# Two-layer sequence trunk with recurrent mixers and seven-product gated feed-forward blocks

A Trainium2 kernel in Tile, and a series of changes to it. Each change is traced through the code, then its result is given.

The kernel runs 1024 tokens in two halves of 512 through two layers, each a sequence mixer followed by a gated feed-forward block; layer 1's mixer is `mlstm`, taken in four chunks of 128 tokens per half. Most products are three TensorE matmuls on float32r high and low parts, accumulated in PSUM tiles of one bank each (tags `mm` and `aux`, four slots each). Class `Ffn` forms its products from sums and differences of operand blocks and parks intermediates in DRAM tiles such as `d_s`, `d_p` and `d_y`. Main generators are traced by `run`, which steps side generators between their yields, while weights arrive in the order of `W.src`. Tile's tracked dependencies order the engines, and the SBUF tiles of `unit` and `small` share 30 slots of tag `u` and 13 of tag `s`.

## The inputs

The reference program's inputs, by name, type and shape:

~~~text
x: float32 [1, 1024, 1024]
pre_mix_g: float32 [2, 1024]
post_mix_g: float32 [2, 1024]
pre_ffn_g: float32 [2, 1024]
post_ffn_g: float32 [2, 1024]
ab_w_in: float32 [1, 1024, 2048]
ab_b_in: float32 [1, 2048]
conf_conv_w: float32 [1, 31, 512]
conf_conv_b: float32 [1, 512]
conf_ln_g: float32 [1, 512]
conf_ln_b: float32 [1, 512]
lru_conv_w: float32 [1, 4, 512]
lru_conv_b: float32 [1, 512]
lru_w_a: float32 [1, 8, 64, 64]
lru_b_a: float32 [1, 8, 64]
lru_w_x: float32 [1, 8, 64, 64]
lru_b_x: float32 [1, 8, 64]
lru_lambda: float32 [1, 512]
ab_w_out: float32 [1, 1024, 1024]
ml_w_in: float32 [1, 1024, 3088]
ml_b_in: float32 [1, 3088]
ml_head_g: float32 [1, 1024]
ml_w_out: float32 [1, 1024, 1024]
ffn_w_gate: float32 [2, 1024, 2816]
ffn_w_up: float32 [2, 1024, 2816]
ffn_w_down: float32 [2, 2816, 1024]
~~~

## The kernel

This version passes the check below. Parts that the changes do not touch are left out, as marked.

~~~python
from contextlib import ExitStack
import concourse.bass as bass
import concourse.tile as tile
from concourse import mybir
from concourse.masks import make_identity
from concourse._compat import with_exitstack
F32 = mybir.dt.float32
F32R = mybir.dt.float32r
BF16 = mybir.dt.bfloat16
AF = mybir.ActivationFunctionType
OP = mybir.AluOpType
P = 128
D = 1024
S = 1024
T = 512
NT = 4
KB = 8
EPS = 1e-6
NFF = 22
CK = 31
RK = 4
NEG = -1.0e30
PACE_A = 1.2
PACE_B = 1.2
PACE_M = 1.0
VEC = {}
# ... lines 27 to 32 left out
NV = _n
@with_exitstack
def trunk(ctx: ExitStack, tc: tile.TileContext, x, w_in, w_out, w_gate, w_up, w_down,
          m_in, m_v, m_g, m_out, lru_w, vecs, post_mix, post_ffn, v_bias, out):
    nc = tc.nc
    cp = ctx.enter_context(tc.tile_pool(name="cp", bufs=1))
    wp = ctx.enter_context(tc.tile_pool(name="wp", bufs=4))
    up = ctx.enter_context(tc.tile_pool(name="up", bufs=1))
    sp = ctx.enter_context(tc.tile_pool(name="sp", bufs=2))
    dp = ctx.enter_context(tc.tile_pool(name="dp", bufs=1, space=bass.MemoryType.DRAM))
    pp = ctx.enter_context(tc.tile_pool(name="pp", bufs=4, space=bass.MemoryType.PSUM))
    NU = 30
    NS = 13
    def unit(shape, dt=F32, name="u"):
        return up.tile(shape, dt, tag="u", name=name, bufs=NU)
    def small(shape, name):
        return up.tile(shape, F32, tag="s", name=name, bufs=NS)
    def ps_main(name):
        return pp.tile([P, T], F32, tag="mm", name=name, bufs=4)
    def ps_aux(shape, name):
        return pp.tile(shape, F32, tag="aux", name=name, bufs=4)
    vec = cp.tile([P, NV], F32, tag="vec", name="vec")
    def V(name, i=0, n=1):
        o = VEC[name][0] + i
        return vec[:, o:o + n]
    ident = cp.tile([P, P], F32, tag="ident", name="ident")
    make_identity(nc, ident)
    half = cp.tile([P, 8], F32, tag="half", name="half")
    nc.gpsimd.memset(half, -0.5)
    onesl = cp.tile([P, P], F32, tag="onesl", name="onesl")
    nc.gpsimd.memset(onesl, 1.0 / 512.0)
    mask = cp.tile([P, P], F32, tag="mask", name="mask")
# ... lines 65 to 67 left out
    epsc = cp.tile([P, 1], F32, tag="epsc", name="epsc")
    nc.gpsimd.memset(epsc, EPS)
    def raw_tile(shape, name):
        return wp.tile(shape, F32, tag="raw", name=name, bufs=5)
    def hilo(shape, name):
        return (wp.tile(shape, F32R, tag="hi", name=f"whi{name}", bufs=4),
                wp.tile(shape, F32R, tag="lo", name=f"wlo{name}", bufs=4))
    class Stream:
        def __init__(self):
            self.src = []
            self.done = []
            self.used = 0
# ... lines 80 to 98 left out
    W = Stream()
    def mm3(ps, l, r, first, last, more=False):
        kw = {"skip_group_check": True} if more else {}
        nc.tensor.matmul(ps, l[0], r[0], start=first, stop=False, **kw)
        nc.tensor.matmul(ps, l[0], r[1], start=False, stop=False, **kw)
        nc.tensor.matmul(ps, l[1], r[0], start=False, stop=last, **kw)
    def split(dst_hi, dst_lo, src):
        nc.scalar.copy(dst_hi, src)
        nc.vector.tensor_tensor(dst_lo, src, dst_hi.bitcast(F32), op=OP.subtract)
    def rstat(src, name, vector=False, junk=None):
        ss = sp.tile([P, 1], F32, tag="ss", name=f"ss{name}", bufs=4)
        if junk is None:
            junk = sp.tile([P, D], BF16, tag="junk", name=f"junk{name}", bufs=1)
# ... lines 112 to 116 left out
        v = sp.tile([P, 1], F32, tag="sv", name=f"sv{name}", bufs=4)
        nc.vector.tensor_scalar(v, ss, 1.0 / D, EPS, op0=OP.mult, op1=OP.add)
        r = sp.tile([P, 1], F32, tag="sr", name=f"sr{name}", bufs=4)
        nc.gpsimd.tensor_tensor(r, v, half[:, 0:1], op=OP.pow)
        return r
    def row(src, name):
        t = sp.tile([P, D + 16], F32, tag="row", name=name, bufs=1)
        n = src.shape[-1]
        nc.sync.dma_start(t[:, 0:n], src.partition_broadcast(P))
        return t[:, 0:n]
    def load_x(src, t, name):
        xt = unit([P, D], F32, name)
        nc.sync.dma_start(xt, src[t * P:(t + 1) * P])
        return xt
    def scaled(xt, name, vector=False):
        xn = unit([P, D], F32, f"xn{name}")
        r = rstat(xt, name, vector, xn)
# ... lines 134 to 150 left out
    def prenorm(xs, g, res, name):
        xn = []
        for t in range(NT):
            xn.append(scaled(xs[t], f"{name}{t}", t % 2 == 1))
            yield
        yield from to_feature(xn, g, res, name)
    class Out:
        def __init__(self, name):
            self.name = name
            self.y = None
            self.ready = -1
        def alloc(self):
            if self.y is None:
                self.y = [unit([P, D], F32, f"y{self.name}{t}") for t in range(NT)]
    def sandwich(o, src, dst, g_row, h, g_next, feature, wait=0):
        name = o.name
        gr = row(g_row, f"gr{name}")
        xn = []
        for t in range(NT):
            while o.ready < t:
                yield
            y = o.y[t]
            rows = slice((h * NT + t) * P, (h * NT + t + 1) * P)
            xt = load_x(src, h * NT + t, f"xr{name}{t}")
            r = rstat(y, f"p{name}{t}", t % 2 == 1)
            nc.vector.tensor_tensor(y, y, gr, op=OP.mult)
            yield
            nc.vector.scalar_tensor_tensor(xt, y, r, xt, op0=OP.mult, op1=OP.add)
            nc.sync.dma_start(dst[rows], xt)
            yield
            xn.append(scaled(xt, f"n{name}{t}"))
            yield
        for _ in range(wait):
            yield
        yield from feature(xn, g_next, f"n{name}")
    def into(res):
        return lambda xn, g, name: to_feature(xn, g, res, name)
    def sandwich_last(o, src, dst, gr, h):
        name = o.name
        for t in range(NT):
# ... lines 191 to 196 left out
            s2 = sp.tile([P, 2], F32, tag="ss2", name=f"ss2{name}{t}", bufs=2)
            for i in range(2):
                c = slice(i * T, (i + 1) * T)
                junk = sp.tile([P, D], BF16, tag="junk", name=f"junk{name}{t}{i}", bufs=1)
# ... lines 201 to 204 left out
            v = sp.tile([P, 1], F32, tag="sv", name=f"sv{name}{t}", bufs=4)
            nc.vector.tensor_scalar(v, s2[:, 0:1], s2[:, 1:2], EPS, op0=OP.add, op1=OP.add)
            r = sp.tile([P, 1], F32, tag="sr", name=f"sr{name}{t}", bufs=4)
# ... lines 208 to 214 left out
    def in_block(xT, name):
        (w,) = W.get(1)
        ps = ps_main(f"pi{name}")
        for k in range(KB):
            mm3(ps, (w[0][:, k * P:(k + 1) * P], w[1][:, k * P:(k + 1) * P]),
                (xT[k][:, 0], xT[k][:, 1]), k == 0, k == KB - 1)
        return ps
    def accum_out(o, st, b0, b1, first, last, name, by_t=False):
        np_ = (b1 - b0) // 2
        o.alloc()
# ... lines 225 to 246 left out
    def src_out(a, chunk):
        b0, b1 = chunk
        W.src += [a[dh, p] for dh in range(2) for p in range(b0 // 2, b1 // 2)]
    class Project:
        def __init__(self, yT, o, chunks):
            self.yT = yT
            self.o = o
            self.chunks = chunks
            self.us = {}
        def prep(self, i):
            for b in range(*self.chunks[i]):
                if b not in self.us:
                    u = unit([P, 2, T], F32R, f"ys{self.o.name}{b}")
                    split(u[:, 0], u[:, 1], self.yT[b])
                    self.us[b] = u
        def st(self, b, t):
            u = self.us[b]
            return (u[:, 0, t * P:(t + 1) * P], u[:, 1, t * P:(t + 1) * P])
        def run(self, before_last=None):
            self.prep(0)
            for i, c in enumerate(self.chunks):
                last = i == len(self.chunks) - 1
                if last and before_last is not None:
                    before_last()
                self.prep(i)
                yield from accum_out(self.o, self.st, *c, i == 0, last, f"{self.o.name}{c[0]}")
    HP = NFF // 2
    TT = nc.vector.tensor_tensor
    class Ffn:
        def __init__(self, l):
            self.l = l
            self.xa = []
            self.ops = {n: [] for n in ("s2", "s3", "s1", "a22", "s4")}
            self.d_x = dp.tile([KB, P, T], F32, tag=f"fx{l}", name=f"fx{l}")
            self.d_y = dp.tile([NT, P, T], F32, tag=f"fy{l}", name=f"fy{l}")
            self.d_p = dp.tile([HP, 2, P, T], F32, tag=f"fp{l}", name=f"fp{l}")
            self.d_s = {n: dp.tile([HP, P, T], F32, tag=f"f{n}{l}", name=f"f{n}{l}")
                        for n in ("a11", "a12", "a22", "s1", "s2", "s3", "s4")}
            self.d_t = {n: dp.tile([HP, P, T], F32, tag=f"f{n}{l}", name=f"f{n}{l}")
                        for n in ("t1", "t2", "t3", "t4")}
        def feature_a(self, xn, g, name):
            for k in range(KB):
                ps = ps_aux([P, T], f"pt{name}{k}")
                for t in range(NT):
                    nc.tensor.transpose(ps[:, t * P:(t + 1) * P], xn[t][:, k * P:(k + 1) * P], ident)
                u = unit([P, 2, T], F32R, f"xT{name}{k}")
                gk = V(*g(k))
                nc.scalar.activation(u[:, 0], ps, AF.Identity, scale=gk)
                f = small([P, T], f"xf{name}{k}")
                nc.scalar.activation(f, ps, AF.Identity, scale=gk)
                nc.sync.dma_start(self.d_x[k], f)
                nc.vector.scalar_tensor_tensor(u[:, 1], ps, gk, u[:, 0].bitcast(F32), op0=OP.mult,
                                               op1=OP.subtract)
                self.xa.append(u)
                yield
        def feature_b(self, xn, g, name):
            def cast(n, k, f):
                u = unit([P, 2, T], F32R, f"x{n}{name}{k}")
                split(u[:, 0], u[:, 1], f)
                self.ops[n].append(u)
            later = []
            for k in range(KB // 2):
                keep = unit([P, 2, T], F32, f"xk{name}{k}")
                b = [small([P, T], f"xb{name}{k}"), keep[:, 0]]
                a = [small([P, T], f"xa{name}{k}"), keep[:, 1]]
                for j in range(2):
                    i = k + j * (KB // 2)
                    nc.sync.dma_start(a[j], self.d_x[i])
                    ps = ps_aux([P, T], f"pt{name}{i}")
                    for t in range(NT):
                        nc.tensor.transpose(ps[:, t * P:(t + 1) * P], xn[t][:, i * P:(i + 1) * P],
                                            ident)
                    nc.scalar.activation(b[j], ps, AF.Identity, scale=V(*g(i)))
                yield
                s1 = small([P, T], f"xs{name}{k}")
                TT(s1, b[0], b[1], op=OP.add)
                TT(b[0], a[0], b[0], op=OP.subtract)
                TT(a[0], s1, a[0], op=OP.subtract)
                cast("s2", k, a[0])
                yield
                cast("s3", k, b[0])
                TT(a[1], a[1], a[0], op=OP.subtract)
                later.append((s1, b[1], a[1]))
                yield
            self.rest = self.feature_c(later, cast)
        def feature_c(self, later, cast):
            for n, key in enumerate(("s1", "a22", "s4")):
                for k, fs in enumerate(later):
                    cast(key, k, fs[n])
                yield
        def product(self, ps, w, x, first):
            for k in range(KB // 2):
                mm3(ps, (w[0][:, k * P:(k + 1) * P], w[1][:, k * P:(k + 1) * P]),
                    (x[k][:, 0], x[k][:, 1]), first and k == 0, k == KB // 2 - 1, not first)
        def phase0(self, ms):
            l = self.l
            for m in ms:
                ws = W.get(2)
                ps = []
                for i in range(2):
                    p = ps_main(f"p1{l}{m}{i}")
                    self.product(p, (ws[i][0][:, 0:T], ws[i][1][:, 0:T]), self.xa[:4], True)
                    f = small([P, T], f"p1f{l}{m}{i}")
                    nc.scalar.copy(f, p)
                    nc.sync.dma_start(self.d_p[m, i], f)
                    ps.append(p)
                    yield 2.8
                for i in range(2):
                    self.product(ps[i], (ws[i][0][:, T:], ws[i][1][:, T:]), self.xa[4:], False)
                    if i == 0:
                        sg = small([P, T], f"sg{l}{m}")
                        nc.scalar.activation(sg, ps[0], AF.Silu)
                    else:
                        TT(sg, ps[1], sg, op=OP.mult)
                        nc.sync.dma_start(self.d_s["a11"][m], sg)
                    yield 2.8
        def prep1(self, m):
# ... lines 364 to 367 left out
            for kind in range(2):
# ... lines 369 to 373 left out
                nc.sync.dma_start(rj, src[l, m + HP])
                u2 = small([P, T], f"u2{name}")
                nc.sync.dma_start(u2, self.d_p[m, kind])
                t23 = unit([P, 2, T], F32, f"t23{name}")
                t14 = unit([P, 2, T], F32, f"t14{name}")
                sub(t14[:, 0], rj[:, 0:T], ri[:, 0:T], op=OP.subtract)
                sub(t23[:, 0], rj[:, T:], t14[:, 0], op=OP.subtract)
                sub(t23[:, 1], rj[:, T:], rj[:, 0:T], op=OP.subtract)
                sub(t14[:, 1], ri[:, T:], t23[:, 0], op=OP.subtract)
                raw.append((rj, t23, t14))
                res.append({"u2": u2})
            for i, keys in ((1, ("t2", "t3")), (2, ("t1", "t4"))):
                for kind in range(2):
                    hi, lo = hilo([P, 2, T], f"{keys[0]}{l}{m}{'gu'[kind]}")
# ... lines 388 to 397 left out
        def phase1(self, ms):
            l = self.l
            ms = list(ms)
            w_next = self.prep1(ms[0])
            for _ in self.rest:
                pass
            for n, m in enumerate(ms):
                w, h11 = w_next
                u2 = [w[k]["u2"] for k in range(2)]
                u3, c21, b, c = [], [], [], []
                for k in range(2):
                    a = ps_main(f"pa{l}{m}{k}")
                    self.product(a, w[k]["t2"], self.ops["s2"], True)
                    TT(u2[k], a, u2[k], op=OP.add)
                    yield 2.8
                for k in range(2):
                    b.append(ps_main(f"pb{l}{m}{k}"))
                    self.product(b[k], w[k]["t3"], self.ops["s3"], True)
                    u3.append(small([P, T], f"u3{l}{m}{k}"))
                    TT(u3[k], b[k], u2[k], op=OP.add)
                    yield 2.8
                if n + 1 < len(ms):
                    w_next = self.prep1(ms[n + 1])
                for k in range(2):
                    c.append(ps_aux([P, T], f"pc{l}{m}{k}"))
                    self.product(c[k], w[k]["t1"], self.ops["s1"], True)
                    TT(u3[k], c[k], u3[k], op=OP.add)
                    yield 2.8
                nc.scalar.activation(u3[0], u3[0], AF.Silu)
                for k in range(2):
                    self.product(b[k], w[k]["t4"], self.ops["a22"], False)
                    c21.append(small([P, T], f"c21{l}{m}{k}"))
                    TT(c21[k], b[k], u2[k], op=OP.add)
                    yield 2.8
                TT(u3[0], u3[0], u3[1], op=OP.mult)
                nc.sync.dma_start(self.d_s["a22"][m], u3[0])
                nc.scalar.activation(c21[0], c21[0], AF.Silu)
                for k in range(2):
                    self.product(c[k], w[k]["b22"], self.ops["s4"], False)
                    TT(u2[k], c[k], u2[k], op=OP.add)
                    yield 2.8
                nc.scalar.activation(u2[0], u2[0], AF.Silu)
                TT(c21[0], c21[0], c21[1], op=OP.mult)
                TT(u2[0], u2[0], u2[1], op=OP.mult)
                self.sums(m, h11, u2[0], c21[0], u3[0])
# ... lines 443 to 455 left out
        def quarter(self, i, dh, m):
            f = i * HP + m
            return w_down[self.l, dh, f // 2][:, (f % 2) * T:(f % 2 + 1) * T]
        def down_sums(self):
            l = self.l
            sub = nc.gpsimd.tensor_tensor
            for m in range(HP):
                q = []
                for i in range(2):
                    b = unit([P, 2, T], F32, f"wq{l}{m}{i}")
                    for dh in range(2):
                        nc.sync.dma_start(b[:, dh], self.quarter(i, dh, m))
                    q.append(b)
                t = [unit([P, 2, T], F32, f"wt{l}{m}{i}") for i in range(2)]
                sub(t[0][:, 0], q[0][:, 1], q[0][:, 0], op=OP.subtract)
                sub(t[0][:, 1], q[1][:, 1], t[0][:, 0], op=OP.subtract)
                nc.sync.dma_start(self.d_t["t2"][m], t[0][:, 1])
                nc.sync.dma_start(self.d_t["t1"][m], t[0][:, 0])
                sub(t[1][:, 0], q[1][:, 1], q[0][:, 1], op=OP.subtract)
                nc.sync.dma_start(self.d_t["t3"][m], t[1][:, 0])
                sub(t[1][:, 1], q[1][:, 0], t[0][:, 1], op=OP.subtract)
                nc.sync.dma_start(self.d_t["t4"][m], t[1][:, 1])
                yield
        def prep2(self, x, w, m, deep):
# ... lines 480 to 486 left out
            if deep:
                hi = unit([P, 2, T], F32R, f"dhi{name}")
                lo = unit([P, 2, T], F32R, f"dlo{name}")
            else:
                hi, lo = hilo([P, 2, T], "d" + name)
            split(hi, lo, raw)
            return hi, lo
        def down(self, ps, x, w, first, by_t=False):
            def mm(m, t, h):
                hi, lo = h
                c = slice(t * P, (t + 1) * P)
                mm3(ps[t], (hi[:, 0, c], lo[:, 0, c]), (hi[:, 1], lo[:, 1]), first and m == 0,
                    m == HP - 1, not first)
            if by_t:
                hs = [self.prep2(x, w, m, m >= 4) for m in range(HP)]
                for t in range(NT):
                    for m in range(HP):
                        mm(m, t, hs[m])
                    yield t
                return
            for m in range(HP):
                h = self.prep2(x, w, m, False)
                for t in range(NT):
                    mm(m, t, h)
                yield None
        def down_first(self):
            a = [ps_main(f"d1{self.l}{t}") for t in range(NT)]
            for _ in self.down(a, "a11", (0, 0), True):
                yield 2.8
            for t in range(NT):
                f = small([P, T], f"y1{self.l}{t}")
                nc.scalar.copy(f, a[t])
                nc.sync.dma_start(self.d_y[t], f)
        def phase2(self, oa, ob, by_t=False):
            l = self.l
            oa.alloc()
            ob.alloc()
            lo, hi = slice(0, T), slice(T, 2 * T)
            ya, yb = oa.y, ob.y
            u2 = [small([P, T], f"v2{l}{t}") for t in range(NT)]
            for t in range(NT):
                nc.sync.dma_start(u2[t], self.d_y[t])
            for _ in self.down_sums():
                pass
            a = [ps_main(f"d2{l}{t}") for t in range(NT)]
            for _ in self.down(a, "a12", (1, 0), True):
                yield 2.8
            for t in range(NT):
                TT(ya[t][:, lo], a[t], u2[t], op=OP.add)
            b = [ps_aux([P, T], f"d3{l}{t}") for t in range(NT)]
            for _ in self.down(b, "s4", (1, 1), True):
                yield 2.8
            for t in range(NT):
                nc.scalar.copy(ya[t][:, hi], b[t])
            a = [ps_main(f"d6{l}{t}") for t in range(NT)]
            for _ in self.down(a, "s2", "t2", True):
                yield 2.8
            for t in range(NT):
                TT(u2[t], a[t], u2[t], op=OP.add)
            b = [ps_aux([P, T], f"d5{l}{t}") for t in range(NT)]
            for _ in self.down(b, "s1", "t1", True):
                yield 2.8
            for t in range(NT):
                nc.scalar.copy(yb[t][:, hi], b[t])
                TT(ya[t][:, hi], b[t], ya[t][:, hi], op=OP.add)
                TT(ya[t][:, hi], ya[t][:, hi], u2[t], op=OP.add)
                oa.ready = t
            a = [ps_main(f"d7{l}{t}") for t in range(NT)]
            for _ in self.down(a, "s3", "t3", True):
                yield 2.8
            for t in range(NT):
                TT(yb[t][:, hi], a[t], yb[t][:, hi], op=OP.add)
                TT(yb[t][:, hi], yb[t][:, hi], u2[t], op=OP.add)
            for t in self.down(a, "a22", "t4", False, by_t):
                if t is not None:
                    TT(yb[t][:, lo], a[t], u2[t], op=OP.add)
                    ob.ready = t
                yield 7.7 if by_t else 2.8
            if not by_t:
                for t in range(NT):
                    TT(yb[t][:, lo], a[t], u2[t], op=OP.add)
                    ob.ready = t
    lw = cp.tile([P, 8, P], F32, tag="lw", name="lw")
    n8 = cp.tile([P, 4], F32, tag="n8", name="n8")
    p8 = cp.tile([P, 4], F32, tag="p8", name="p8")
    cy = cp.tile([P, 4, CK - 1], F32, tag="cy", name="cy")
    cr = cp.tile([P, 4, RK - 1], F32, tag="cr", name="cr")
    chs = cp.tile([P, 4], F32, tag="chs", name="chs")
    def log1p_exp(dst, e, shape, pool_tag):
        q = sp.tile(shape, F32, tag=pool_tag + "q", name=pool_tag + "q", bufs=1)
        z = sp.tile(shape, F32, tag=pool_tag + "z", name=pool_tag + "z", bufs=1)
# ... lines 578 to 586 left out
    def lru_consts():
# ... lines 588 to 590 left out
        e = sp.tile([P, 4], F32, tag="lce", name="lce", bufs=1)
        m = sp.tile([P, 4], F32, tag="lcm", name="lcm", bufs=1)
        nc.scalar.activation(e, lam, AF.Abs)
        nc.scalar.activation(e, e, AF.Exp, scale=-1.0)
        log1p_exp(p8, e, [P, 4], "lc")
        nc.vector.tensor_scalar(m, lam, -1.0, 0.0, op0=OP.mult, op1=OP.max)
# ... lines 597 to 599 left out
    d_g = [dp.tile([4, P, T], F32, tag=f"dg{h}", name=f"dg{h}") for h in range(2)]
# ... lines 601 to 610 left out
    def pair(m, what, j, n):
        if j % 2 == 0:
            m.pairs[what] = unit([P, 2, 516], F32, f"{what}{m.h}{j}")
        return m.pairs[what][:, j % 2, 0:n]
    def in0(m, xT):
# ... lines 616 to 714 left out
        def mean(src, tmp, name):
            pm = ps_aux([P, T], name)
            nc.vector.tensor_tensor(tmp[0], src[0], src[1], op=OP.add)
            nc.vector.tensor_tensor(tmp[2], src[2], src[3], op=OP.add)
            nc.vector.tensor_tensor(tmp[0], tmp[0], tmp[2], op=OP.add)
            nc.tensor.matmul(pm, onesl, tmp[0], start=True, stop=True)
            return pm
# ... lines 722 to 761 left out
    m01 = cp.tile([8, T], F32, tag="m01", name="m01")
    nc.gpsimd.memset(m01, 1.0)
    nc.gpsimd.memset(m01.rearrange("p (c j) -> p c j", j=P)[:, :, 0:1], 0.0)
    cst = cp.tile([P, 4, 2, 129], F32, tag="cst", name="cst")
    nc.gpsimd.memset(cst, 0.0)
    mst = cp.tile([8, 1], F32, tag="mst", name="mst")
    nc.gpsimd.memset(mst, 0.0)
    kb8 = cp.tile([P, 4], F32, tag="kb8", name="kb8")
    d_a = [dp.tile([8, T], F32, tag=f"da{h}", name=f"da{h}") for h in range(2)]
    d_o = [dp.tile([8, P, T], F32, tag=f"do{h}", name=f"do{h}") for h in range(2)]
    d_v = [dp.tile([NT, P, 8, 129], F32, tag=f"dv{h}", name=f"dv{h}") for h in range(2)]
    d_qk = [dp.tile([8, P, T], F32, tag=f"dqk{h}", name=f"dqk{h}") for h in range(2)]
    d_w = [dp.tile([8, T], F32, tag=f"dw{h}", name=f"dw{h}") for h in range(2)]
    class Mix1:
        def __init__(self, h):
            self.h = h
            self.o = 0
            self.gates = None
            self.yT = None
            self.pairs = {}
    VG = ((0, 3, 384), (3, 3, 384), (6, 2, 272))
    def in1(m, xT):
        h = m.h
        v = [unit([P, 8, 129], F32, f"v{h}{t}") for t in range(NT)]
        gi = sp.tile([P, NT, 40], F32, tag="gi", name=f"gi{h}", bufs=1)
        gf = sp.tile([P, NT, 8], F32, tag="gf", name=f"gf{h}", bufs=1)
        nc.gpsimd.memset(gi, 0.0)
        for t in range(NT):
            nc.gpsimd.memset(v[t][:, :, 128:129], 1.0)
        vb = row(v_bias, f"vb{h}")
        for g0, gn, w_ in reversed(VG):
            for c in range(2):
                ws = W.get(2)
                for t in range(NT):
                    ps = ps_main(f"pv{h}{g0}{c}{t}")
                    for k in range(4):
                        w = ws[k // 2]
                        o = (k % 2) * w_
                        xk = xT[c * 4 + k]
                        mm3(ps[:, 0:w_], (xk[:, 0, t * P:(t + 1) * P], xk[:, 1, t * P:(t + 1) * P]),
                            (w[0][:, o:o + w_], w[1][:, o:o + w_]), k == 0, k == 3)
                    n = gn * P
                    d = v[t][:, g0:g0 + gn, 0:128]
                    p3 = ps[:, 0:n].rearrange("p (a b) -> p a b", b=P)
                    add = vb[:, g0 * P:g0 * P + n].rearrange("p (a b) -> p a b", b=P)
                    nc.vector.tensor_tensor(d, p3, add if c == 0 else d, op=OP.add)
                    if w_ > n:
                        for j, d in ((0, gi[:, t, 0:8]), (8, gf[:, t])):
                            add = vb[:, D + j:D + j + 8]
                            nc.vector.tensor_tensor(d, ps[:, n + j:n + j + 8],
                                                    add if c == 0 else d, op=OP.add)
                    if g0 == 0 and c == 1:
                        nc.sync.dma_start(d_v[h][t], v[t])
                    yield 2.6 * w_ / T
            m.gates = (gi, gf)
        for b in range(8):
            ps = in_block(xT, f"mq{h}{b}")
            u = small([P, T], f"qk{h}{b}")
            if b < 4:
                nc.scalar.activation(u, ps, AF.Identity, bias=V("ml_b", b))
            else:
                nc.scalar.activation(u, ps, AF.Identity, bias=kb8[:, b - 4:b - 3], scale=0.125)
            nc.sync.dma_start(d_qk[h][b], u)
            yield 5.2
        for b in range(8):
            ps = in_block(xT, f"mo{h}{b}")
            u = small([P, T], f"o{h}{b}")
            nc.scalar.activation(u, ps, AF.Sigmoid, bias=V("ml_b", 8 + b))
            nc.sync.dma_start(d_o[h][b], u)
            m.o = b
            yield 5.2
    def mlstm(m):
        h = m.h
        while m.gates is None:
            yield
        gi, gf = m.gates
        e = sp.tile([P, NT, 8], F32, tag="ge", name=f"ge{h}", bufs=1)
        l = sp.tile([P, NT, 8], F32, tag="gl", name=f"gl{h}", bufs=1)
        nc.scalar.activation(e, gf, AF.Abs)
        nc.scalar.activation(e, e, AF.Exp, scale=-1.0)
        log1p_exp(l, e, [P, NT, 8], "mg")
        nc.vector.scalar_tensor_tensor(gi[:, :, 32:40], gf, 0.0, l, op0=OP.min, op1=OP.subtract)
        yield
        yield
        pg = ps_aux([P, T], f"pgt{h}")
        for t in range(NT):
            nc.tensor.transpose(pg[0:40, t * P:(t + 1) * P], gi[:, t], ident)
        ig = small([P, T], f"ig{h}")[0:8]
        lf = small([P, T], f"lf{h}")[0:8]
        nc.scalar.copy(ig, pg[0:8])
        nc.scalar.copy(lf, pg[32:40])
        yield
        b = small([P, T], f"gb{h}")[0:8]
        nc.vector.tensor_tensor_scan(b, m01, lf, 0.0, op0=OP.mult, op1=OP.add)
        yield
# ... lines 857 to 861 left out
        nc.vector.tensor_tensor(ce[0:8], ig, b, op=OP.subtract)
        nc.scalar.activation(ce[32:40], mm, AF.Exp, scale=-1.0)
        yield
        av = b
        nc.vector.tensor_tensor(av, b, mm, op=OP.subtract)
        nc.sync.dma_start(d_a[h], av)
        iw = ig
        for c in range(NT):
            pm = mst[:, 0:1] if c == 0 else mm[:, c * P - 1:c * P]
            nc.scalar.activation(iw[:, c * P:(c + 1) * P], av[:, c * P:(c + 1) * P], AF.Exp, bias=pm)
        nc.vector.tensor_copy(mst, mm[:, T - 1:T])
        nc.sync.dma_start(d_w[h], iw)
        yield
        m.yT = []
        for c in range(NT):
            cs = slice(c * P, (c + 1) * P)
            ab = unit([P, 8, P], F32, f"ab{h}{c}")
            nc.sync.dma_start(ab, d_a[h][:, cs].partition_broadcast(P))
            iwb = small([P, 4, P], f"iwb{h}{c}")
            dw = d_w[h].rearrange("(a s) j -> s a j", s=2)
            for s in range(2):
                nc.sync.dma_start(iwb[s * 64:(s + 1) * 64], dw[s, :, cs].partition_broadcast(64))
            qk = unit([P, 8, P], F32, f"qk{h}{c}")
            nc.sync.dma_start(qk, d_qk[h][:, :, cs].rearrange("a p j -> p a j"))
            vt = unit([P, 8, 129], F32, f"vt{h}{c}")
            nc.sync.dma_start(vt, d_v[h][c])
            pc = ps_aux([P, 40], f"pc{h}{c}")
            nc.tensor.transpose(pc, ce[:, cs], ident[0:40, 0:40])
            cem = sp.tile([P, 40], F32, tag="cem", name=f"cem{h}{c}", bufs=2)
            nc.vector.tensor_copy(cem, pc)
            yield
            pk = ps_aux([P, T], f"pk{h}{c}")
            for i in range(4):
                nc.tensor.transpose(pk[:, i * P:(i + 1) * P], qk[:, 4 + i], ident)
            yield
            for hd in range(8):
                nc.vector.scalar_tensor_tensor(ab[:, hd], ab[:, hd], cem[:, hd:hd + 1], mask,
                                               op0=OP.add, op1=OP.add)
# ... lines 900 to 904 left out
            if not begin:
                qi = small([P, 4, P], f"qi{h}{c}")
                for i in range(4):
                    nc.vector.tensor_tensor(qi[:, i], qk[:, i], iwb[:, i], op=OP.mult)
            yield
            kw = small([P, 8, 64], f"kw{h}{c}")
# ... lines 911 to 913 left out
            for s in range(2):
                sc = ps_aux([P, 4, P], f"sc{h}{c}{s}")
                for i in range(4):
                    nc.tensor.matmul(sc[:, i], qk[s * 64:(s + 1) * 64, 4 + i],
                                     qk[s * 64:(s + 1) * 64, i], start=True, stop=True)
                scs.append(sc)
            yield
            pr = unit([P, 8, P], F32, f"pr{h}{c}")
            prv = pr.rearrange("p (i s) j -> p s i j", s=2)
            ewv = ew.rearrange("p (i s) j -> p s i j", s=2)
# ... lines 924 to 926 left out
            yield
            va = unit([P, 8, 128], F32, f"nu{h}{c}")
            den = sp.tile([P, 8], F32, tag="den", name=f"den{h}{c}", bufs=2)
            for i in range(4):
                pn = ps_aux([P, 2, 129], f"pn{h}{c}{i}")
                if not begin:
                    nc.tensor.matmul(pn, qi[:, i], cst[:, i], start=True, stop=False)
                for s in range(2):
                    nc.tensor.matmul(pn[:, s], pr[:, 2 * i + s], vt[:, 2 * i + s], start=begin,
                                     stop=begin or s == 1)
                nc.scalar.copy(va[:, 2 * i:2 * i + 2], pn[:, :, 0:128])
                nc.vector.tensor_copy(den[:, 2 * i:2 * i + 2], pn[:, :, 128])
                yield
            if not (h == 1 and c == NT - 1):
                for i in range(4):
                    pu = ps_aux([P, 2, 129], f"pu{h}{c}{i}")
                    kwp = kw[:, 2 * i:2 * i + 2].rearrange("p a b -> p (a b)")
                    nc.tensor.matmul(pu, kwp, vt[:, 2 * i:2 * i + 2], start=True, stop=True)
                    for s in range(2):
                        rr = slice(s * 64, (s + 1) * 64)
                        nc.vector.scalar_tensor_tensor(cst[rr, i, s], cst[rr, i, s],
                                                       iwb[rr, i, P - 1:P], pu[rr, s],
                                                       op0=OP.mult, op1=OP.add)
                    yield
            ss = sp.tile([P, 8], F32, tag="hss", name=f"hss{h}{c}", bufs=2)
            for hd in range(8):
                junk = sp.tile([P, P], BF16, tag="junkh", name=f"jh{h}{c}{hd}", bufs=1)
                nc.scalar.activation(junk, va[:, hd], AF.Square, accum_out=ss[:, hd:hd + 1])
            yield
            nc.vector.scalar_tensor_tensor(den, den, -1.0, den, op0=OP.mult, op1=OP.max)
            nc.vector.tensor_tensor(den, den, cem[:, 32:40], op=OP.max)
            nc.vector.scalar_tensor_tensor(den, den, EPS, den, op0=OP.mult, op1=OP.mult)
            nc.vector.scalar_tensor_tensor(ss, ss, 1.0 / 128.0, den, op0=OP.mult, op1=OP.add)
            nc.vector.tensor_scalar(ss, ss, 1e-37, None, op0=OP.max)
            rr = sp.tile([P, 8], F32, tag="hrr", name=f"hrr{h}{c}", bufs=2)
            nc.gpsimd.tensor_tensor(rr, ss, half, op=OP.pow)
            yield
            nc.vector.tensor_tensor(va, va, rr[:, :, None].to_broadcast([P, 8, 128]), op=OP.mult)
            yield
            oc = unit([P, 8, P], F32, f"oc{h}{c}")
            nc.sync.dma_start(oc, d_o[h][:, :, cs].rearrange("a p j -> p a j"))
            if c == 0:
                m.yT = [pair(m, "myT", i, T) for i in range(8)]
            yield
            for g in range(2):
                ph = ps_aux([P, 4, P], f"ph{h}{c}{g}")
                for i in range(4):
                    nc.tensor.transpose(ph[:, i], va[:, 4 * g + i], ident)
                for i in range(4):
                    hd = 4 * g + i
                    nc.vector.scalar_tensor_tensor(m.yT[hd][:, cs], ph[:, i],
                                                   V("head_g", hd), oc[:, hd], op0=OP.mult,
                                                   op1=OP.mult)
                yield
    def src_proj(a, chunks):
        for c in chunks:
            src_out(a, c)
    def src_ffn(l, ms):
        for m in ms:
            W.src += [w_gate[l, m], w_up[l, m]]
    def src_in1():
        W.src += [m_g[p] for p in range(4)]
        W.src += [m_v[g, p] for g in (1, 0) for p in range(4)]
        W.src += [m_in[b] for b in range(16)]
    CUT = 12
    EARLY = range(0, HP - 1)
    LATE = range(HP - 1, HP)
    OUT0 = ((4, 8), (0, 4))
    OUT1 = ((0, 4), (4, 8))
    W.src += [w_in[b] for b in IN0] + [w_in[b] for b in IN0[:CUT]]
    src_proj(w_out, OUT0)
    W.src += [w_in[b] for b in IN0[CUT:]]
    src_ffn(0, EARLY)
    src_proj(w_out, OUT0)
    src_ffn(0, LATE)
    src_in1()
    src_in1()
    o_part = W.src[-8:]
    del W.src[-8:]
    src_proj(m_out, OUT1)
    W.src += o_part
    src_ffn(1, EARLY)
    src_proj(m_out, OUT1)
    src_ffn(1, LATE)
    x1 = dp.tile([S, D], F32, tag="x1", name="x1")
    x2 = dp.tile([S, D], F32, tag="x2", name="x2")
    x3 = dp.tile([S, D], F32, tag="x3", name="x3")
    sides = []
    def start(gen, pace):
        s = [gen, pace, 0.0]
        sides.append(s)
        return s
    def step(cost):
# ... lines 1020 to 1026 left out
    def until(s, cond):
        while s in sides and not cond():
            if next(s[0], 0) == 0:
                sides.remove(s)
    def drain(s):
        if s in sides:
            sides.remove(s)
            for _ in s[0]:
                pass
    def run(gen, n=None):
        for i, cost in enumerate(gen):
            step(cost)
            if n is not None and i + 1 == n:
                return
    def gm(l):
        return lambda k: ("g_mix", 8 * l + k)
    def gf(l):
        return lambda k: ("g_ffn", 8 * l + k)
    xa, xb, xma, xmb = ([] for _ in range(4))
    xs = [load_x(x, t, f"x0{t}") for t in range(NT)]
    nc.sync.dma_start(vec, vecs)
    for _ in prenorm(xs, gm(0), xa, "a0"):
        pass
    def second():
        xs = [load_x(x, NT + t, f"x1{t}") for t in range(NT)]
        yield from prenorm(xs, gm(0), xb, "b0")
    f0, f1 = Ffn(0), Ffn(1)
    ma, mb = Mix0(0), Mix0(1)
    nb_ = start(second(), 0.5)
    sa = start(mixer0(ma), PACE_A)
    run(in0(ma, xa))
    drain(nb_)
    gb = in0(mb, xb)
    run(gb, CUT)
    until(sa, lambda: all(4 + j in ma.yT for j in range(4)))
    oa = Out("oA")
    ga = start(sandwich(oa, x, x1, post_mix[0:1], 0, gf(0), f0.feature_a), 1.2)
    run(Project(ma.yT, oa, OUT0).run(lambda: drain(sa)))
    sb = start(mixer0(mb), PACE_B)
    run(gb)
    drain(ga)
    run(f0.phase0(EARLY))
    drain(sb)
    ob = Out("oB")
    gb = start(sandwich(ob, x, x1, post_mix[0:1], 1, gf(0), f0.feature_b), 1.0)
    run(Project(mb.yT, ob, OUT0).run())
    run(f0.phase0(LATE))
    run(f0.down_first())
    drain(gb)
    run(f0.phase1(range(HP)))
    fa, fb = Out("fA"), Out("fB")
    ga = start(sandwich(fa, x1, x2, post_ffn[0:1], 0, gm(1), into(xma), 8), 1.0)
    run(f0.phase2(fa, fb))
    drain(ga)
    gb = start(sandwich(fb, x1, x2, post_ffn[0:1], 1, gm(1), into(xmb), 8), 1.0)
    na, nb = Mix1(0), Mix1(1)
    run(in1(na, xma))
    drain(gb)
    sa = start(mlstm(na), PACE_M)
    gb = in1(nb, xmb)
    run(gb, 32)
    drain(sa)
    pa = Out("pA")
    ga = start(sandwich(pa, x2, x3, post_mix[1:2], 0, gf(1), f1.feature_a), 1.2)
    run(Project(na.yT, pa, OUT1).run())
    run(gb)
    drain(ga)
    sb = start(mlstm(nb), PACE_M)
    run(f1.phase0(EARLY))
    drain(sb)
    pb = Out("pB")
    gb = start(sandwich(pb, x2, x3, post_mix[1:2], 1, gf(1), f1.feature_b), 1.0)
    run(Project(nb.yT, pb, OUT1).run())
    run(f1.phase0(LATE))
    run(f1.down_first())
    drain(gb)
    run(f1.phase1(range(HP)))
    ea, eb = Out("eA"), Out("eB")
    gr = row(post_ffn[1:2], "grE")
    ga = start(sandwich_last(ea, x3, out, gr, 0), 0.2)
    gb = start(sandwich_last(eb, x3, out, gr, 1), 1.0)
    run(f1.phase2(ea, eb, True))
    drain(ga)
    drain(gb)
    assert W.used == len(W.src)
def _layout(i):
    import numpy as np
    def a(n):
        return np.asarray(i[n])
    def blocks(w):
        d, f = w.shape
        return np.ascontiguousarray(
            w.reshape(d // P, P, f // P, P).transpose(2, 1, 0, 3).reshape(f // P, P, d))
    def pairs(w):
        e, f = w.shape
        return np.ascontiguousarray(
            w.reshape(e // (2 * P), 2, P, f // T, T).transpose(3, 0, 2, 1, 4)
            .reshape(f // T, e // (2 * P), P, 2 * T))
    def cols(v):
        return v.reshape(-1, P).T
    def taps(w):
        return w.T.reshape(4, P, -1).transpose(1, 0, 2).reshape(P, -1)
    ml = a("ml_w_in")[0]
    mlb = a("ml_b_in")[0]
    def kpairs(w):
        n = w.shape[1]
        return np.ascontiguousarray(w.reshape(4, 2, P, n).transpose(0, 2, 1, 3).reshape(4, P, 2 * n))
# ... lines 1134 to 1149 left out
    return {
# ... lines 1151 to 1161 left out
        "vecs": np.ascontiguousarray(vec),
        "post_mix": a("post_mix_g"),
        "post_ffn": a("post_ffn_g"),
        "v_bias": np.concatenate([mlb[1024:2048], mlb[3072:3088]]).reshape(1, 1040),
    }
_INS = ["x", "w_in", "w_out", "w_gate", "w_up", "w_down", "m_in", "m_v", "m_g", "m_out", "lru_w", "vecs",
        "post_mix", "post_ffn", "v_bias"]
def kernel(**inputs):
# ... lines 1170 to 1175 left out
    for name in _INS:
        arrays[f"in_{name}"] = lay[name]
        args.append(nc.dram_tensor(f"in_{name}", lay[name].shape, F32, kind="ExternalInput").ap())
    args.append(nc.dram_tensor("out_0", (S, D), F32, kind="ExternalOutput").ap())
# ... lines 1180 to 1184 left out
~~~

## The check

Each version is built for the chip and then run in the instruction-level simulator with its race detector on. The run must end, and the outputs must be finite and agree with the reference within bounds. A version can fail by a data race (a PSUM bank conflict among them), a semaphore race, a deadlock, NaN or inf, wrong values, a read of memory that it has not written, or a refusal by the build. The simulator fills memory that was never written with NaN and refuses most reads of bytes that still belong to an earlier tile. Tile gives a tile its slot at its first write; tiles of one tag take their slots in the order in which the code first writes them, while other ready work may be reordered; a deadlock over slots is found when the kernel is built.

## Change 1, to the kernel above

~~~diff
--- before.py
+++ after.py
@@ -1071,7 +1071,6 @@
     gb = start(sandwich(ob, x, x1, post_mix[0:1], 1, gf(0), f0.feature_b), 1.0)
     run(Project(mb.yT, ob, OUT0).run())
     run(f0.phase0(LATE))
-    run(f0.down_first())
     drain(gb)
     run(f0.phase1(range(HP)))
     fa, fb = Out("fA"), Out("fB")
@@ -1098,7 +1097,6 @@
     gb = start(sandwich(pb, x2, x3, post_mix[1:2], 1, gf(1), f1.feature_b), 1.0)
     run(Project(nb.yT, pb, OUT1).run())
     run(f1.phase0(LATE))
-    run(f1.down_first())
     drain(gb)
     run(f1.phase1(range(HP)))
     ea, eb = Out("eA"), Out("eB")
~~~

The change removes both calls of `down_first`, the generator that forms the `a11` product and stores it to `d_y`, and leaves `phase2` as it was. Two things are to be checked: whether the order in which `mm` and `s` tiles are first written stays free of deadlock without those calls, and whether every block of `d_y` that `phase2` loads into `u2` has been written by then.

`down_first` takes four `ps_main` tiles and four `small` tiles, and all of them end inside it: `nc.scalar.copy(f, a[t])` is the last reader of each `mm` tile, and `nc.sync.dma_start(self.d_y[t], f)` of each `s` tile. Without the calls these requests only disappear. The side work they would have stepped is finished by `drain(gb)`; `feature_b` holds at most six of the 13 `s` slots there, four `s1` tiles with `b[0]` and `a[0]`. `phase1` then keeps at most one `a` and two `b` tiles in four `mm` slots. No circle forms.

`d_y` is a DRAM tile of four blocks, one per `t`. Its only writer is the store in `down_first`, for `t` from 0 to 3. `phase2` still issues `nc.sync.dma_start(u2[t], self.d_y[t])` for all four blocks, and no write comes before it.

The first load in layer 0's `phase2` therefore reads memory never written, which the simulator holds as NaN. On a chip `u2` would carry stale bytes in place of the `a11` product into both `ya` and `yb`.

Verdict: it produces NaN or inf.

Result: the version produced NaN or inf.

~~~text
NonfiniteError: fy0_224 has 65536 nan elements, 100%
~~~

## Change 2, to the kernel above

~~~diff
--- before.py
+++ after.py
@@ -873,6 +873,13 @@
         nc.sync.dma_start(d_w[h], iw)
         yield
         m.yT = []
+        def load(c):
+            qk = unit([P, 8, P], F32, f"qk{h}{c}")
+            nc.sync.dma_start(qk, d_qk[h][:, :, c * P:(c + 1) * P].rearrange("a p j -> p a j"))
+            vt = unit([P, 8, 129], F32, f"vt{h}{c}")
+            nc.sync.dma_start(vt, d_v[h][c])
+            return qk, vt
+        loaded = load(0)
         for c in range(NT):
             cs = slice(c * P, (c + 1) * P)
             ab = unit([P, 8, P], F32, f"ab{h}{c}")
@@ -948,6 +955,8 @@
                                                        iwb[rr, i, P - 1:P], pu[rr, s],
                                                        op0=OP.mult, op1=OP.add)
                     yield
+            if c + 1 < NT:
+                loaded = load(c + 1)
             ss = sp.tile([P, 8], F32, tag="hss", name=f"hss{h}{c}", bufs=2)
             for hd in range(8):
                 junk = sp.tile([P, P], BF16, tag="junkh", name=f"jh{h}{c}{hd}", bufs=1)
@@ -1001,8 +1010,8 @@
     src_ffn(0, LATE)
     src_in1()
     src_in1()
-    o_part = W.src[-8:]
-    del W.src[-8:]
+    o_part = W.src[-6:]
+    del W.src[-6:]
     src_proj(m_out, OUT1)
     W.src += o_part
     src_ffn(1, EARLY)
@@ -1068,7 +1077,7 @@
     run(f0.phase0(EARLY))
     drain(sb)
     ob = Out("oB")
-    gb = start(sandwich(ob, x, x1, post_mix[0:1], 1, gf(0), f0.feature_b), 1.0)
+    gb = start(sandwich(ob, x, x1, post_mix[0:1], 1, gf(0), f0.feature_b, 6), 1.0)
     run(Project(mb.yT, ob, OUT0).run())
     run(f0.phase0(LATE))
     run(f0.down_first())
@@ -1086,6 +1095,7 @@
     gb = in1(nb, xmb)
     run(gb, 32)
     drain(sa)
+    run(gb, 2)
     pa = Out("pA")
     ga = start(sandwich(pa, x2, x3, post_mix[1:2], 0, gf(1), f1.feature_a), 1.2)
     run(Project(na.yT, pa, OUT1).run())
@@ -1095,7 +1105,7 @@
     run(f1.phase0(EARLY))
     drain(sb)
     pb = Out("pB")
-    gb = start(sandwich(pb, x2, x3, post_mix[1:2], 1, gf(1), f1.feature_b), 1.0)
+    gb = start(sandwich(pb, x2, x3, post_mix[1:2], 1, gf(1), f1.feature_b, 6), 1.0)
     run(Project(nb.yT, pb, OUT1).run())
     run(f1.phase0(LATE))
     run(f1.down_first())
~~~

The change adds a `load` helper to `mlstm`, called before and inside the chunk loop, keeps the loop's own `qk` and `vt` loads, moves two output-gate blocks ahead of `Project`, and lengthens two sandwich waits. Two things are to be checked: whether the order of `W.src` matches the order of the `W.get` calls, and whether the `u` slots taken by `load`'s tiles are freed without deadlock.

`in1(nb, xmb)` yields 24 times in the `VG` loops (three groups, two values of `c`, four of `t`) and eight times for `qk`, so `run(gb, 32)` stops before the first output-gate block. `run(gb, 2)` then makes two `W.get(1)` calls, for `m_in[8]` and `m_in[9]`; `Project` draws `m_out`, and `run(gb)` makes the last six. `o_part = W.src[-6:]` moves exactly `m_in[10]` to `m_in[15]` behind `src_proj(m_out, OUT1)`. The two orders agree.

`load` fills a `qk` and a `vt` by DMA, and `mlstm(na)` and `mlstm(nb)` are each started after their own `in1` has been traced to its end, so the sources have their writers. Nothing reads `loaded`: the loop's own `qk` and `vt` serve every use. The DMA is thus the only accessor of each added tile, and its end frees the slot without waiting for any later instruction.

The six added yields write nothing and keep four `xn` tiles. `feature_b` then adds four `keep`, four `s2` and four `s3`; with eight `xa` that is 24 of 30 slots.

Verdict: it passes the check.

Result: the version passed the check.

## Change 3, on top of change 2

~~~diff
--- before.py
+++ after.py
@@ -888,10 +888,7 @@
             dw = d_w[h].rearrange("(a s) j -> s a j", s=2)
             for s in range(2):
                 nc.sync.dma_start(iwb[s * 64:(s + 1) * 64], dw[s, :, cs].partition_broadcast(64))
-            qk = unit([P, 8, P], F32, f"qk{h}{c}")
-            nc.sync.dma_start(qk, d_qk[h][:, :, cs].rearrange("a p j -> p a j"))
-            vt = unit([P, 8, 129], F32, f"vt{h}{c}")
-            nc.sync.dma_start(vt, d_v[h][c])
+            qk, vt = loaded
             pc = ps_aux([P, 40], f"pc{h}{c}")
             nc.tensor.transpose(pc, ce[:, cs], ident[0:40, 0:40])
             cem = sp.tile([P, 40], F32, tag="cem", name=f"cem{h}{c}", bufs=2)
~~~

The change drops the loads of `qk` and `vt` at the top of each chunk in `mlstm` and takes both tiles from `loaded` instead. Two things are to be checked: whether `loaded` holds chunk `c` of `d_qk[h]` and `d_v[h]` at the start of every iteration, and whether the `u` slots suffice when `load(c + 1)` takes its two before chunk `c` has ended.

`loaded = load(0)` stands before the loop, and `if c + 1 < NT:` stands at the level of the chunk body, outside the `if` that guards the `pu` products. It therefore runs for `c` = 0, 1 and 2 in both halves. `load` slices `c * P:(c + 1) * P` from its own argument, the same columns as `cs`, and reads `d_v[h][c]`. Iteration `c` thus starts with chunk `c`. All of `d_qk[h]` and `d_v[h]` has its writers before the `mlstm` of half `h` starts, because that half's `in1` has been run to its end.

The call `load(c + 1)` follows the `pu` products. From there to the end of the chunk every line is printed, and none reads the old `qk` or `vt`, so both slots can be released by instructions already issued.

Beside `in1(nb, xmb)` the live `u` tiles are eight entries of `xmb`, four `v`, four `myT` pairs, one chunk's `ab`, `qk`, `vt`, `pr`, `va`, `oc`, `ew` if its left-out line takes a `u` tile, and the two loaded ahead: at most 25 of 30. Beside `f1.phase0(EARLY)`, eight `xa` replace `xmb` and `v`, which gives at most 21.

Verdict: it passes the check.

Result: the version passed the check.

## Change 4, to the kernel above

~~~diff
--- before.py
+++ after.py
@@ -548,8 +548,10 @@
                 yield 2.8
             for t in range(NT):
                 nc.scalar.copy(yb[t][:, hi], b[t])
-                TT(ya[t][:, hi], b[t], ya[t][:, hi], op=OP.add)
-                TT(ya[t][:, hi], ya[t][:, hi], u2[t], op=OP.add)
+            for _ in self.down(b, "s4", (1, 1), False):
+                yield 2.8
+            for t in range(NT):
+                TT(ya[t][:, hi], b[t], u2[t], op=OP.add)
                 oa.ready = t
             a = [ps_main(f"d7{l}{t}") for t in range(NT)]
             for _ in self.down(a, "s3", "t3", True):
~~~

The change makes `phase2` add the `s4` product onto the `s1` product in `b` after `yb`'s high half is copied, then writes `ya`'s high half from `b` and `u2`. Two things are to be checked: whether `down(b, "s4", (1, 1), False)` accumulates onto the `s1` sums only after those copies, and whether `ya`'s high half ends with each of its terms exactly once.

`nc.scalar.copy(yb[t][:, hi], b[t])` reads each `b[t]` before the new `down` writes the same PSUM tile, and Tile orders that write after the read. With `first` False, `mm3` gets `first and m == 0`, so all 33 matmuls per bank (11 values of `m`, three each) run with `start=False`. The page "PSUM — Partial Sum Buffer" of the Trainium skill states that such a matmul adds where the written bit is set and that a ScalarE access leaves the bits alone. The `s1` group set them over all 128 partitions and 512 columns. `yb` keeps `s1` alone, and `b` becomes `s1` plus `s4`.

The earlier `d3` product still puts `s4` into `ya[t][:, hi]`, but `TT(ya[t][:, hi], b[t], u2[t], op=OP.add)` overwrites that half without reading it. By then `u2` holds the `d_y` block plus the `s2` product. The half ends as `s1` plus `s4` plus `u2`, each once.

`oa.ready` is set only after this write, so in layer 0 `sandwich` waits at `while o.ready < t:` through the added yields, and `b` fills the four `aux` slots undisturbed.

Verdict: it passes the check.

Result: the version passed the check.

## Change 5, on top of change 3

~~~diff
--- before.py
+++ after.py
@@ -952,8 +952,6 @@
                                                        iwb[rr, i, P - 1:P], pu[rr, s],
                                                        op0=OP.mult, op1=OP.add)
                     yield
-            if c + 1 < NT:
-                loaded = load(c + 1)
             ss = sp.tile([P, 8], F32, tag="hss", name=f"hss{h}{c}", bufs=2)
             for hd in range(8):
                 junk = sp.tile([P, P], BF16, tag="junkh", name=f"jh{h}{c}{hd}", bufs=1)
~~~

The change removes the call `load(c + 1)` from the chunk loop of `mlstm`, leaving `load(0)` before the loop as the only load of `qk` and `vt`. Two things are to be checked: whether `qk` and `vt` hold the columns of chunk `c` in every iteration, and whether the `u` slots suffice for as long as the tiles in `loaded` stay live.

`loaded` is assigned once, by `loaded = load(0)` before the chunk loop, and every iteration executes `qk, vt = loaded`. `load(0)` copies columns 0 to 127 of `d_qk[h]` and block `d_v[h][0]`. No printed line writes either tile afterwards, so iterations 1, 2 and 3 see the queries, keys and values of chunk 0. The rest of each iteration moves on: `ab`, `iwb`, `ce[:, cs]` and `oc` are all taken at `cs`.

From `c` = 1 the numerator in `pn` and the state update in `pu` therefore combine chunk 0's data with chunk `c`'s gates. The result goes into `m.yT[hd][:, cs]`. With `h` = 0 and 1 this reaches tokens 128 to 511 and 640 to 1023, three chunks of four in each half; `cst`, updated even in half 0's last chunk, takes the error into half 1's first chunk too, and layer 1's output projection carries it into `out`.

The slots hold. Both tiles stay live to their last reader in chunk 3, two slots in all. Beside `in1(nb, xmb)` that makes at most 23 of 30: eight `xmb`, four `v`, four `myT`, and seven chunk tiles. Every read finds written, finite data, and the output is wrong.

Verdict: it gives wrong values.

Result: the version gave wrong values.

~~~text
output 0 (1, 1024, 1024): relative error 6.701e-01 (under 2e-2 is asked for); farthest at (0, 896, 426): -2.197829484939575 for 6.647789001464844
~~~

## Change 6, to the kernel above

~~~diff
--- before.py
+++ after.py
@@ -523,26 +523,23 @@
             ob.alloc()
             lo, hi = slice(0, T), slice(T, 2 * T)
             ya, yb = oa.y, ob.y
+            for _ in self.down_sums():
+                pass
+            a = [ps_main(f"d1{l}{t}") for t in range(NT)]
+            for _ in self.down(a, "a11", (0, 0), True):
+                yield 2.8
             u2 = [small([P, T], f"v2{l}{t}") for t in range(NT)]
             for t in range(NT):
-                nc.sync.dma_start(u2[t], self.d_y[t])
-            for _ in self.down_sums():
-                pass
-            a = [ps_main(f"d2{l}{t}") for t in range(NT)]
-            for _ in self.down(a, "a12", (1, 0), True):
+                nc.scalar.copy(u2[t], a[t])
+            b = [ps_aux([P, T], f"d6{l}{t}") for t in range(NT)]
+            for _ in self.down(b, "s2", "t2", True):
                 yield 2.8
             for t in range(NT):
-                TT(ya[t][:, lo], a[t], u2[t], op=OP.add)
-            b = [ps_aux([P, T], f"d3{l}{t}") for t in range(NT)]
-            for _ in self.down(b, "s4", (1, 1), True):
+                TT(u2[t], b[t], u2[t], op=OP.add)
+            for _ in self.down(a, "a12", (1, 0), False):
                 yield 2.8
             for t in range(NT):
-                nc.scalar.copy(ya[t][:, hi], b[t])
-            a = [ps_main(f"d6{l}{t}") for t in range(NT)]
-            for _ in self.down(a, "s2", "t2", True):
-                yield 2.8
-            for t in range(NT):
-                TT(u2[t], a[t], u2[t], op=OP.add)
+                nc.scalar.copy(ya[t][:, lo], a[t])
             b = [ps_aux([P, T], f"d5{l}{t}") for t in range(NT)]
             for _ in self.down(b, "s1", "t1", True):
                 yield 2.8
~~~

The change reorders the first half of `phase2`, computing the `a11` product there, accumulating `a12` onto it in `a`, moving the `s2` product into `b`, and removing the `s4` product with its copy. Two things are to be checked: whether `ya[t][:, hi]` is written before the `TT` after the `s1` product reads it, and whether `a` keeps its `a11` sums until `a12` is added.

`oa.alloc()` names the four `ya` tiles without writing them. In the new order the only write to `ya[t]` before the `s1` product is `nc.scalar.copy(ya[t][:, lo], a[t])`, columns 0 to 511. The line that filled columns 512 to 1023, `nc.scalar.copy(ya[t][:, hi], b[t])`, left together with the `s4` product. After the `s1` product `TT(ya[t][:, hi], b[t], ya[t][:, hi], op=OP.add)` still takes that half as its second input.

At `t` = 0 in layer 0 the half has never been written. The slot came with the write of the low half, and the bytes of the high half are still those of an earlier `u` tile, a tag that the operand tiles of `phase1` also used. The read is refused there. A chip would add those stale bytes, and the `s4` term would be missing as well.

The `a11` sums hold. They sit in four `mm` tiles, `nc.scalar.copy(u2[t], a[t])` only reads them, the `s2` product goes to `aux` tiles, and `down(a, "a12", (1, 0), False)` runs with `start=False` throughout, adding onto them.

Verdict: it reads memory that it has not written, or goes out of bounds.

Result: the version read memory that it had not written, or went out of bounds.

~~~text
RuntimeError: Attempt to read data for sbuf tensor yfA0_6284 (id: 895) accessed memory that's potentially conflicting with
  - xs4noB3_4063 (line 47, id: 618)
~~~
